# A change to a kernel

A Trainium2 kernel in raw Bass. Each change is traced through the code before it is run; then its result is given, and at the end why.

## The inputs

From the reference program:

~~~python
D_MODEL = 2048
BATCH = 1
SEQ = 256
DEPTH = 1
N_MEM = 256
D_MIX = 2 * D_MODEL
D_SSD = D_MIX // 2
D_SC = D_MIX - D_SSD
SSD_HEADDIM = 64
SSD_HEADS = D_SSD // SSD_HEADDIM
SSD_GROUPS = 4
SSD_STATE = 128
SSD_CONV = 4
SSD_CHUNK = 256
D_XBC = D_SSD + 2 * SSD_GROUPS * SSD_STATE
DT_MIN = 1e-3
DT_MAX = 1e-1
SC_CONV = 3
SC_GROUPS = 16
XA_HEADS = 4
XA_HEADDIM = 128
D_XA = XA_HEADS * XA_HEADDIM
D_FF = ((8 * D_MODEL + 3 * 256 - 1) // (3 * 256)) * 256
NORM_EPS = 1e-5
D_IN_PROJ = D_SSD + D_XBC + SSD_HEADS + 3 * D_SC
IN_SPLITS = [D_SSD,
             D_SSD + D_XBC,
             D_SSD + D_XBC + SSD_HEADS,
             D_SSD + D_XBC + SSD_HEADS + D_SC,
             D_SSD + D_XBC + SSD_HEADS + 2 * D_SC]
D_MIX_2 = D_MODEL
D_POOL = D_MIX_2 // 4
D_HYENA = 3 * D_MIX_2 // 8
D_GMLP = D_MIX_2 - D_POOL - D_HYENA
POOL_WINDOWS = (2, 4, 8, 16)
N_POOL_GROUPS = len(POOL_WINDOWS)
POOL_GROUP_DIM = D_POOL // N_POOL_GROUPS
HYENA_GROUP_DIM = 128
CHUNK = 128
def setup_inputs(seed=0):
    out = dict(first_inputs(seed))
    for name, value in second_inputs(seed + 1).items():
        if name != "x":
            out[name + "_2"] = value
    return out
def setup_inputs(seed=0):
    import zlib
    import numpy as np
    out = dict(_drawn_inputs(seed))
    spreads = {}
    factors = {'ssd_conv_b': 3.171,
     'd_skip': 6.956,
     'ssd_norm': 4.543,
     'sc_norm': 4.616,
     'mem_norm': 8.0,
     'norm_xa': 8.0,
     'norm_ffn': 4.46,
     'pool_b_2': 6.734,
     'hy_short_b_2': 8.0,
     'hy_filt_freq1_2': 8.0,
     'hy_filt_freq2_2': 23.059,
     'gm_ln_g_2': 3.082,
     'gm_ln_b_2': 8.0,
     'ffn_conv_b_2': 5.179,
     'norm_ffn_2': 3.046}
    for name, (base, spread) in spreads.items():
        noise = np.random.default_rng([zlib.crc32(name.encode()), seed]).standard_normal(out[name].shape)
        drawn = base * np.exp(spread * noise) if base else spread * noise
        out[name] = __import__('jax').numpy.asarray(drawn.astype(out[name].dtype))
    for name, factor in factors.items():
        out[name] = (out[name] * factor).astype(out[name].dtype)
    return out
~~~

## The kernel

This version passes the check below. Parts that the changes do not touch are left out, as marked.

~~~python
import concourse.bass as bass
from concourse import mybir
F32 = mybir.dt.float32
F32R = mybir.dt.float32r
ALU = mybir.AluOpType
ACT = mybir.ActivationFunctionType
AX = mybir.AxisListType
D = 2048
FT = 44
UN = 1024
NRAW = 4
NW = 4
# ... lines 13 to 24 left out
for _n, _c in PARAMS:
# ... lines 26 to 30 left out
for _n, _c in [("X1", 8192), ("XG", 8192), ("wh", NW * UN), ("wl", NW * UN), ("A", 13824), ("raw", NRAW * UN), ("hT", 4096),
               ("T", 13 * 256), ("R", 6 * 264), ("RS", 512), ("par", NPAR), ("ident", 128), ("ones", 128), ("gg", 16)]:
# ... lines 33 to 37 left out
        self.n, self.kind, self.i, self.src, self.c = n, kind, i, src, c
        self.groups, self.X, self.w, self.kn, self.ph = groups, X, w, kn, ph
        self.pair = (n + (ph > 2)) % 2 if pair is None else pair
        self.before = self.behind = None
# ... lines 42 to 44 left out
    def wait_ge(self, sem, n):
        if self.passed.get(id(sem), 0) < n:
            self.e.wait_ge(sem, n)
            self.passed[id(sem)] = n
EVAC = ("k", "u", "c", "b", "bc", "xs", "z", "q", "gate", "up", "hv", "hx1", "hx0", "pool", "gu")
CONV = {"c": 3, "bc": 4, "xs": 4, "hv": 3, "hx1": 3, "hx0": 3, "gate2": 3, "up2": 3}
PATTERN = {2: "CCCCCSCC", 3: "SCSCSCSC"}
# ... lines 52 to 57 stand in the diff
        col = Col(len(cols), kind, i, src, c, list(groups), X, w, kn, ph, pair)
        col.before = ([None] + [d for d in cols if d.pair == col.pair])[-1]
        cols.append(col)
        if run:
            units.extend((col, g) for g in col.groups)
        return col
    side = [add("u", 0, "w_sc", 0, range(4), "1", 0, run=False), add("c", 0, "w_sc", 16, range(4), "1", 0, run=False),
            add("b", 0, "w_sc", 8, range(4), "1", 0, pair=2, run=False)]
    units.extend((col, g) for g in range(4) for col in side)
# ... lines 67 to 95 left out
    units.extend((col, 0) for col in wo[0:4])
    for g in range(4):
        units.extend((col, g) for col in side)
# ... lines 99 to 101 left out
    def group(q, ph):
        col = add("G", q, "w_gu", q - 2, (), "1", ph, w=512, pair=4, run=False)
        pattern = PATTERN.get(q, "SCSCSCSC")
        summed = iter(range(pattern.count("S")))
        plain = iter(range(pattern.count("S"), 8))
        for kind in pattern:
# ... lines 108 to 114 left out
    def ffn1(ph, wg, wu, wd, after):
# ... lines 116 to 118 left out
        for q in range(2, 2 + NG):
            col = group(q, ph)
# ... lines 121 to 128 left out
    def sums(c, chunk, ph, high=False):
        return add("t", c, "w_downp", c, [k // 2 for k in chunk[::2]], "F0", ph, w=512, kn=2, pair=c % 2 + 2 * high)
    def ffn2(ph, wg, wu, wd, after):
        done = 0
        for p in range(FT // 2):
            add("gate", 22 + p, wg, p, range(4), "1", ph)
# ... lines 135 to 146 stand in the diff
            add(kind, c, "w_in_2", base + c, range(4), "1", 3)
        if kind == "gv":
            add("gv", 0, "w_gv0", 0, range(8), "1", 3, w=512, kn=2)
            add("gv", 1, "w_gv1", 0, range(4), "1", 3)
# ... lines 151 to 155 left out
    for col in cols:
        mine = [u for u, (c, g) in enumerate(units) if c is col]
        col.first, col.last = mine[0], mine[-1]
    return cols, units
COLS, UNITS = columns()
# ... lines 161 to 167 stand in the diff
        n = len(what)
        if part(u) == "b":
            q = len(nth) // 4
            what += [(c.src, c.c, 2 * g[1]), (c.src, c.c, 2 * g[1] + 1)]
            assert n % NRAW < NRAW - 1
            slot.update({u: n + 1, u + 1: n, u + 2: n, u + 3: n})
# ... lines 174 to 185 stand in the diff
        return [("P2", (j, 0), 1), ("P4", (j, 1), 1), ("P3", (j, 0), 0), ("P8", (j, 1), 0)]
    return {"b": [("P3", ("S", 3), 0), ("P2", (2 * j + 1, 0), 1)],
            "a": [("P1", (2 * j, 0), 0)],
            "c": [("P5", ("S", 0), 0), ("P7", ("S", 2), 1)],
# ... lines 190 to 198 stand in the diff
def convs(col):
    return CONV.get(col.kind + "2" if col.kind in ("gate", "up") and col.ph == 4 else col.kind, 0)
def tables():
    ev = cv = rt = rd = 0
    EV, CV, RT, RD, prev = {}, {}, {}, {}, {}
    last = {}
    taken = {}
    for c in COLS:
        if c.kind in EVAC:
# ... lines 208 to 210 left out
        if c.kind == "r":
            rt += 2
# ... lines 213 to 219 stand in the diff
                          ("S", c.kind in ("c", "b", "bc", "xs", "gate", "up", "hx1", "pool", "gu") or (c.kind == "rn" and c.i))):
            if has:
                prev[what, c.n] = last.get((what, c.n % 2))
                last[what, c.n % 2] = c
        if c.kind in ("r", "rn"):
# ... lines 225 to 228 left out
EVN, CVN, RTN, RDN, PREV = tables()
U_OSC = [[c for c in COLS if c.src == "w_osc"][7].last, [c for c in COLS if c.src == "w_osc"][-1].last]
U_OSSD = [c for c in COLS if c.src == "w_ossd"][-1].last
U_X1 = [max(c.last for c in COLS if c.X == "1" and c.ph == ph) for ph in range(5)]
U_O = [c for c in COLS if c.src == "w_o"][-1].last
U_V = of("v")[0].last
# ... lines 235 to 245 stand in the diff
    def put(s, piece, i):
        at.setdefault(s, []).append((piece, i))
# ... lines 248 to 265 left out
    for c in GROUPS:
# ... lines 267 to 274 left out
        put(U_SUM[c.i] + 2, "gsum1", c)
        put(e + 1, "gsum2", c)
        put(e + 2, "gsum3", c)
        put(e + 2, "gsilu1", c)
# ... lines 279 to 284 stand in the diff
        put(step, "nsq", (0, p))
# ... lines 286 to 295 left out
    for st in range(2):
# ... lines 297 to 305 left out
    for c in COLS:
        e = c.last
        es = max(e + 1, {"u": 13, "c": 13, "b": 14, "hv": U_DOWN[0][-1].last + 8}.get(c.kind, 0))
        if c.kind in ("gate", "up"):
            es = max(es, U_O + 7 if c.ph == 2 else U_OUT2 + 7)
        if c.kind in EVAC:
# ... lines 312 to 332 left out
        if c.kind in ("bc", "xs"):
# ... lines 334 to 371 left out
        if c.kind == "rn":
# ... lines 373 to 379 left out
            if c.i == 7:
# ... lines 381 to 385 left out
                root(e + 4, ni, (0, 1, 1, 3 if ni == 4 else 2))
# ... lines 387 to 395 stand in the diff
                    put(e + 6, "nfin2b", 0)
                    put(e + 6, "nbc2", 0)
                    put(e + 7, "ntr2", 0)
# ... lines 399 to 405 stand in the diff
            if c.groups[0] == 16:
                put(e + 1, "hb", c)
# ... lines 408 to 418 stand in the diff
            s = of("q")[0].last
# ... lines 420 to 429 left out
        if c.kind == "up":
            if convs(c):
                put(es + 1, "conv", c)
            late = 3 if c.i == FT - 1 else 0
            if late:
                put(es + 3, "conv2", c)
            d = 1 + (c.ph == 4 or c.i > 0) + late
# ... lines 437 to 442 stand in the diff
            put(s + 6, "fw3", 0)
# ... lines 444 to 458 left out
        if c.kind in ("hv", "hx1", "hx0"):
# ... lines 460 to 510 left out
OTHER = {"nmm", "nmm2", "ntr", "ntr2", "snt", "bmm", "dt5", "cbm", "ssd0", "ssd3", "sn0", "fz1m", "fz2m", "fhm", "fkm", "ztm", "zfm", "zim",
         "gmm", "pool1", "att0", "att3", "htr", "gtr", "hb"}
# ... lines 513 to 519 stand in the diff
        if broken.get(a, set()) - {"bmm", "fhm"}:
            order += [TWOS if q == 0 else HEAD if q % 4 == 1 else EVEN for q in range(b - a)]
# ... lines 522 to 531 left out
def program(nc, T_):
# ... lines 533 to 544 left out
    XG = at("XG", 8192, F32R)
    Gf = at("Gf", 8192, F32, base="XG")
    raw = at("raw", NRAW * UN)
    wh = at("wh", NW * UN, F32R)
# ... lines 549 to 556 left out
    A = at("A", 13824)
    XM = at("XM", 13824, F32R, base="A")
    pguards = [nc.psum_tensor(f"ps{i}", [128, 512], F32) for i in range(8)]
    banks = [g.__enter__() for g in pguards]
# ... lines 561 to 565 left out
    hi, lo, mm, mm0, hbP = sem("hi"), sem("lo"), sem("mm"), sem("mm0"), sem("hbP")
    evA, evD, evS, cvA, cvV = (sem(n) for n in ("evA", "evD", "evS", "cvA", "cvV"))
    rA, rD, rP = sem("rA"), sem("rD"), sem("rP")
    mh, ml, x1h, x1l = sem("mh"), sem("ml"), sem("x1h"), sem("x1l")
    bsh, bsl, yh, yl, oh, ol, ph, pl, poh, pol, hoh, hol, guh, gul = (sem(n) for n in (
        "bsh", "bsl", "yh", "yl", "oh", "ol", "ph", "pl", "poh", "pol", "hoh", "hol", "guh", "gul"))
    sq, acc, fold, nmm, nsq, nv = (sem(n) for n in ("sq", "acc", "fold", "nmm", "nsq", "nv"))
    sq2, acc2, fold2, nmm2, fA, fv, hA, hP = (sem(n) for n in ("sq2", "acc2", "fold2", "nmm2", "fA", "fv", "hA", "hP"))
# ... lines 574 to 582 left out
    qk, sm, dv, ex, pt, ptc, pv = (sem(n) for n in ("qk", "sm", "dv", "ex", "pt", "ptc", "pv"))
    gs, pr = sem("gs"), sem("pr")
    fP, fV, fl, fsA, fsV = sem("fP"), sem("fV"), sem("fl"), sem("fsA"), sem("fsV")
    zm, zP, zA, zfP, zfA, zfV, zkV, zkG, ziP, ziV, hoV = (sem(n) for n in (
        "zm", "zP", "zA", "zfP", "zfA", "zfV", "zkV", "zkG", "ziP", "ziV", "hoV"))
# ... lines 588 to 595 stand in the diff
        return GD + sum(10 if U_SUM[d.i] else 2 for d in GROUPS[:c.i - 2])
    def P(name, i=0, p=128):
        return par[0:p, POFF[name] + i:POFF[name] + i + 1]
    def a_(off, n, p=128):
        return A[0:p, off:off + n]
    def tile(i, n=1):
        return Tt[:, 256 * i:256 * (i + n)]
    def EVb(c, i=0, n=1):
        return tile(2 * (c.n % 2) + i, n)
    def Sb(c, i=0, n=1):
        return tile(4 + 2 * (c.n % 2) + i, n)
# ... lines 607 to 609 left out
    def hp(q, st):
        return hT[:, 1024 * q + 512 * st:1024 * q + 512 * st + 512]
    def ocol(a, st, n=1):
        return vT[:, 160 + a + st:160 + a + st + n]
    gfin = lambda q: a_(4096 + 512 * q, 512)
    def bank(c, i):
        return banks[2 * c.pair + i]
# ... lines 617 to 630 left out
    Ts = Rt[:, 528:1056].rearrange("p (k n) -> p k n", k=2)[:, :, 3:259]
# ... lines 632 to 644 stand in the diff
        r, what = SLOT[u] % NRAW, part(u)
        if what == "c":
            return Tc
        if what == "d":
# ... lines 649 to 705 left out
    def kt_in(kt):
        return kt if kt < 8 else kt - 36
    def pl_in(kt):
        if kt < 8:
            return kt
        return 2 * (kt // 4) + kt % 4 // 2 + 4 if kt < FT else kt - FT + 8 + 2 * NG
# ... lines 712 to 775 left out
        return banks[4 if ni in (2, 4, 5) else 6]
# ... lines 777 to 791 left out
    def sync(e):
        w = Waits(e)
        def load(n):
            src, a, b = LOADS[n]
# ... lines 796 to 805 left out
        col, g = UNITS[0]
# ... lines 807 to 859 left out
        for st, waits, a, b in ((0, ((outA, 2),), 0, 2), (0, ((outV, 2),), 2, 4), (1, ((outV, 3),), 2, 3), (1, ((outA, 3),), 0, 1),
                                (1, ((outV, 4),), 3, 4)):
# ... lines 862 to 868 left out
    def tensor(e):
# ... lines 870 to 873 left out
        def group(u):
            c, (what, j) = UNITS[u]
            w.wait_ge(lo, halves(u))
# ... lines 877 to 884 stand in the diff
                    elif c.i == 2:
                        w.wait_ge(evD, EVN[GROUPS[0].n - (1 if key in ("P3", "P8") else 2)])
                    elif c.i == 3:
                        if key in ("P2", "P3", "P4", "P8"):
                            w.wait_ge(rD, RDN[GROUPS[0].n + (1 if key in ("P2", "P3") else 2)])
                        else:
                            w.wait_ge(pl, 10)
                    elif key in ("P2", "P3", "P4", "P8"):
                        w.wait_ge(gD, gD0(c) - (2 if U_SUM[c.i - 1] else 0))
                        w.wait_ge(pl, 8 + 2 * (c.i - 2))
                    else:
# ... lines 896 to 903 stand in the diff
                W1, W2 = (ring[:, o + 512 * half:o + 512 * half + 512] for ring in (wh, wl))
                e.matmul(b, xh, W1, start=u == first, stop=False)
                e.matmul(b, xh, W2, start=False, stop=False)
                t = e.matmul(b, xl, W1, start=False, stop=u == last)
# ... lines 908 to 918 stand in the diff
            if u == c.first and c.src == "w_o" and c.i in (1, 2):
                w.wait_ge(ol, 2 * c.i)
            elif u == c.first and c.before:
                p = c.before
                if p.kind == "v":
                    w.wait_ge(vc, 2 * p.i + 2)
                elif p.kind == "gv":
# ... lines 926 to 936 stand in the diff
                w.wait_ge(lo, halves(u))
            st, sp = u == c.first, u == c.last
            if c.src == "w_gv1":
                for kk in range(c.kn):
# ... lines 941 to 943 left out
                    b0 = (u % NW) * UN + kk * c.w
                    W1, W2 = wh[:, b0:b0 + 256], wl[:, b0:b0 + 256]
                    for i in range(2):
                        xh, xl = x[:, i * 128:i * 128 + 128], x[:, 256 + i * 128:384 + i * 128]
                        e.matmul(bank(c, i)[:, 0:256], xh, W1, start=st and kk == 0, stop=False)
# ... lines 949 to 965 stand in the diff
                    t.then_inc(mm0, 1)
            elif c.src == "w_o":
                for kk in [k for k in tiles if k < 4]:
                    X, kx, s, n = xtile(c, kk)
                    w.wait_ge(s, n)
                    xh, xl = X[:, kx * 512:kx * 512 + 256], X[:, kx * 512 + 256:kx * 512 + 512]
                    for i in range(2):
                        b0 = (u % NW) * UN + kk * 256 + 128 * i
# ... lines 974 to 976 left out
            else:
                order = ONE if c.w == 128 else ORDER[u]
                for kk, i, low in order:
# ... lines 980 to 983 left out
                    b0 = (u % NW) * UN + kk * c.w + 128 * i
# ... lines 985 to 999 left out
        def turn(dst, src, n=128, p=128):
            return e.transpose(dst, src, ident[0:p, 0:p])
        for s in STEPS:
# ... lines 1003 to 1020 left out
            for piece, i in PLAN[s]:
# ... lines 1022 to 1074 left out
                if piece == "htr":
# ... lines 1076 to 1078 left out
                    w.wait_ge(rD, RDN[RN[5][7].n])
                    if i > 1:
                        w.wait_ge(htA, 2 * i - 2)
                    for st in range(2):
# ... lines 1083 to 1089 stand in the diff
                    w.wait_ge(bsqV, j + 1)
                    if j > 1:
# ... lines 1092 to 1244 left out
    def scalar(e):
        w = Waits(e)
        def copy(out, in_, scale=1.0):
            return e.activation(out, in_, ACT.Copy, scale=scale)
# ... lines 1249 to 1254 left out
        for s in STEPS:
            for piece, i in PLAN[s]:
# ... lines 1257 to 1345 left out
                if piece == "nrs2":
                    w.wait_ge(nmm2, 2)
                    w.wait_ge(evS, EVN[[c for c in COLS if c.src == "w_up"][-1].n])
                    copy(rsb(3), banks[5][:, 256:512]).then_inc(fA, 1)
                if piece == "hscale":
                    w.wait_ge(x1l, 16 * 3 + i + 1)
                    w.wait_ge(sq, 8 * 4)
                    w.wait_ge(sq2, 16)
                    copy(hk(i), hk(i), P("norm_final", i)).then_inc(hA, 1)
                if piece == "hev":
                    q, st = i
# ... lines 1357 to 1383 stand in the diff
                        for q in range(2):
                            w.wait_ge(og, 2 * q + st + 1)
                            w.wait_ge(nv, 35 + 5 * st)
                            copy(a_(2048 * st + 512 * q, 512), hp(q, st), ocol(14, st)).then_inc(outA, 1)
                    w.wait_ge(outA, 4)
                    e.dma_start(T_["out"][:, 2560:3072], a_(2560, 512)).then_inc(d_out[2], 16)
                if piece == "vcopy":
                    w.wait_ge(*((mm, U_V + 1) if i else (mm0, 1)))
                    w.wait_ge(nv, 10)
                    copy(vv(i), bank(VC, i)[:, :], col_of(1, 4 + i, 1)).then_inc(vc, 1)
                if piece in ("ev", "res"):
                    w.wait_ge(mm, i.last + 1)
# ... lines 1396 to 1528 left out
                if piece == "gsilu":
                    for n in range(2):
                        if convs(i):
                            w.wait_ge(cvV, CVN[i.n] - 1 + n)
                        else:
                            w.wait_ge(evS, EVN[i.n] - 1 + n)
                        e.activation(Sb(i, n), Sb(i, n), ACT.Silu).then_inc(gs, 1)
                if piece == "sb0":
# ... lines 1537 to 1539 left out
                    if i:
                        w.wait_ge(sbV, SBV + 5 * i - 1)
                    for n in range(2):
                        w.wait_ge(x1l, 16 * 2 + 2 * i + n + 1)
                        copy(Rt[:, 264 * n + 3:264 * n + 259], hk(2 * i + n), P("norm_ffn", 2 * i + n)).then_inc(sbA, 1)
# ... lines 1545 to 1550 stand in the diff
                    if i.i == 2:
                        w.wait_ge(pl, 8)
                        w.wait_ge(nrs, 4)
                    copy(gU, gbank(i, "P1")[:, :]).then_inc(gE, 1)
                if piece == "gsilu1":
                    for h, buf in enumerate((gU, gW)):
                        if not U_SUM[i.i]:
                            w.wait_ge(mm, i.last + 1)
                            w.wait_ge(gT, GT + 2 * (i.i - 2))
                            w.wait_ge(pl, 8)
                            w.wait_ge(nrs, 4)
                            src = gbank(i, ("P2", "P4")[h])[:, :]
                        else:
                            w.wait_ge(gD, gD0(i) + 5 + h)
                            src = buf
# ... lines 1566 to 1572 left out
                if piece == "prodh":
                    for n in range(2):
                        kt = 2 * i.i + n
# ... lines 1576 to 1595 left out
                if piece == "fsplit":
                    w.wait_ge(fP, 8)
                    for q in range(2):
                        w.wait_ge(fV, 24 + 2 * i + q)
                        src = (dec[:, 768 * i:768 * i + 768], hf[:, 1536 * i:1536 * i + 768])[q]
# ... lines 1601 to 1643 left out
    def vector(e):
        w = Waits(e)
        def tt(out, a, b, op):
            return e.tensor_tensor(out, a, b, op)
        def ts(out, a, s1, s2, op0, op1=None):
            return e.tensor_scalar(out, a, s1, s2, op0, op1) if op1 is not None else e.tensor_scalar(out, a, s1, s2, op0)
        def stt(out, a, s1, b, op0, op1):
            return e.scalar_tensor_tensor(out, a, s1, b, op0, op1)
        for s in STEPS:
            for piece, i in PLAN[s]:
# ... lines 1654 to 1673 left out
                if piece == "td":
# ... lines 1675 to 1679 left out
                    w.wait_ge(tS, TS + 3 * q + 2)
                    tt(Td[:, 512:1024], raw[:, r + 512:r + 1024], Td[:, 0:512], ALU.subtract).then_inc(tS, 1)
                if piece == "sb1":
                    A11, A21, A12, A22 = (blk(n) for n in range(4))
                    S1, S2, S3, S4 = (blk(4 + n) for n in range(4))
                    w.wait_ge(sbA, SBA + 3 * i + 2)
                    w.wait_ge(sbV, SBV + 5 * i)
                    stt(S1, A21, -1.0, A22, ALU.mult, ALU.subtract).then_inc(sbV, 1)
                    tt(S3, A11, A21, ALU.subtract).then_inc(sbV, 1)
                    w.wait_ge(sbV, SBV + 5 * i + 1)
                    stt(S2, S1, -1.0, A11, ALU.mult, ALU.subtract).then_inc(sbV, 1)
                    w.wait_ge(sbV, SBV + 5 * i + 3)
                    tt(S4, A12, S2, ALU.subtract).then_inc(sbV, 1)
# ... lines 1693 to 1698 stand in the diff
                    tt(gV_, gU, gbank(i, "P6")[:, :], ALU.add).then_inc(gD, 1)
                    w.wait_ge(gD, d + 1)
                    tt(gW, gV_, gbank(i, "P7")[:, :], ALU.add).then_inc(gD, 1)
                if piece == "gsum1":
                    d = gD0(i)
                    w.wait_ge(gD, d + 2)
                    tt(gX, gW, gbank(i, "P5")[:, :], ALU.add).then_inc(gD, 1)
                    tt(gV_, gV_, gbank(i, "P5")[:, :], ALU.add).then_inc(gD, 1)
                if piece in ("gsum2", "gsum3"):
                    d = gD0(i)
                    w.wait_ge(mm, i.last + 1)
                    w.wait_ge(gD, d + 4)
# ... lines 1711 to 2019 left out
                if piece == "prod":
                    c = i
                    gate = COLS[c.n - 1]
                    for n in range(2):
                        kt = 2 * c.i + n
# ... lines 2025 to 2030 left out
                if piece == "prodl":
                    c = i
                    for n in range(2):
                        kt = 2 * c.i + n
# ... lines 2035 to 2078 left out
                if piece == "fsplit":
                    for q in range(2):
                        w.wait_ge(fsA, 4 + 2 * i + q)
                        w.wait_ge(fV, 24 + 2 * i + q)
                        src = (dec[:, 768 * i:768 * i + 768], hf[:, 1536 * i:1536 * i + 768])[q]
# ... lines 2084 to 2226 left out
                if piece == "tsum":
                    w.wait_ge(mm, i.last + 1)
                    first = not i.groups[0]
# ... lines 2230 to 2247 left out
                if piece == "ores":
                    c = i
                    w.wait_ge(mm, c.last + 1)
                    for st in range(2):
                        p = [d for d in U_DOWN[1] if d.c == c.c and d.n < c.n]
                        if p:
                            w.wait_ge(rD, RDN[p[-1].n] - 1 + st)
                        else:
                            w.wait_ge(htA, 2 * c.c + st + 1)
                        tt(hp(c.c, st), hp(c.c, st), bank(c, st)[:, :], ALU.add).then_inc(rD, 1)
# ... lines 2258 to 2265 stand in the diff
                    tt(ocol(8, 0, 2), ocol(0, 0, 2), ocol(2, 0, 2), ALU.add).then_inc(fv, 1)
                    w.wait_ge(fv, 9)
                    tt(ocol(8, 0, 2), ocol(8, 0, 2), ocol(4, 0, 2), ALU.add).then_inc(fv, 1)
                    w.wait_ge(fv, 10)
                    ts(ocol(8, 0, 2), ocol(8, 0, 2), MEAN, EPS[6], ALU.mult, ALU.add).then_inc(fv, 1)
# ... lines 2271 to 2276 stand in the diff
                        w.wait_ge(nv, t0 + 1)
# ... lines 2278 to 2281 left out
                        stt(u, y, v, y, ALU.mult, ALU.mult).then_inc(nv, 1)
                        w.wait_ge(nv, t0 + 4)
                        stt(y, u, 1.5, y, ALU.add, ALU.mult).then_inc(nv, 1)
# ... lines 2285 to 2291 stand in the diff
        e.memset(Rt[:, :], 0.0).then_inc(s_ones, 1)
        def add(out, a, b, op=ALU.add):
            return e.tensor_tensor(out, a, b, op)
        for s in STEPS:
            for piece, i in PLAN[s]:
                if piece == "nsq" and 0 < i[1] < 7:
# ... lines 2298 to 2300 left out
                    w.wait_ge(sq, 8 * no(ni) + p + 1)
# ... lines 2302 to 2306 left out
                if piece == "nsq2" and 0 < i < 7:
                    a0 = tile(10, 2)
                    w.wait_ge(sq2, 2 * i + 2)
                    w.wait_ge(acc2, i - 1)
                    add(a0, a0, EVb(RN[4][i], 0, 2)).then_inc(acc2, 1)
                    if i == 6:
                        w.wait_ge(acc2, 6)
                        add(a0[:, 0:256], a0[:, 0:256], a0[:, 256:512]).then_inc(acc2, 1)
                if piece == "hscale":
# ... lines 2316 to 2321 stand in the diff
                        w.wait_ge(cvV, CVN[p.n])
                    else:
                        w.wait_ge(s_ones, 2)
                    for n in range(2):
                        w.wait_ge(evS, EVN[i.n] - 1 + n)
                        add(Rb(i, n)[:, 3:259], Sb(i, n), Uo[n], ALU.mult).then_inc(cG, 1)
                if piece == "bmul":
                    for n in range(2):
                        w.wait_ge(evS, EVN[i.n] - 1 + n)
                        w.wait_ge(cvV, CVN[COLS[i.n - 1].n] - 1 + n)
                        if i.i:
                            w.wait_ge(bsl, 2 * i.i)
                        add(Vo[n], Sb(i, n), Co[n], ALU.mult).then_inc(bG, 1)
# ... lines 2335 to 2375 left out
def kernel(**inputs):
# ... lines 2377 to 2381 left out
    I = {k: np.asarray(v) for k, v in inputs.items()}
# ... lines 2383 to 2395 left out
    arr = {}
    arr["w_zx"] = pack(w_in[:, 0:5120])
    wd = np.zeros((2048, 128), f)
# ... lines 2399 to 2407 left out
        arr[n] = pack(I[n][0])
    for n in ("w_gate", "w_up"):
        arr[n] = pack(I[n][0][:, 0:1024])
    gu = np.stack([I[n][0][:, 1024:5632].reshape(16, 128, 9, 512) for n in ("w_up", "w_gate")], axis=3)
    arr["w_gu"] = np.ascontiguousarray(gu.transpose(2, 0, 1, 3, 4)).reshape(9, 16, 128, 1024)
    arr["w_in_2"] = pack(I["w_in_2"][0][:, 0:3584])
    arr["w_gv0"] = pack(I["w_in_2"][0][:, 3584:4096], 512, 2)
    arr["w_gv1"] = pack(I["w_in_2"][0][:, 4096:4352])
    arr["w_out_2"] = pack(I["w_out_2"][0])
# ... lines 2417 to 2422 stand in the diff
    arr["xT"] = fm(I["x"][0])
    arr["memT"] = fm(I["mem"][0])
    v = I["mem"][0]
    arr["mtok"] = np.ascontiguousarray(v.reshape(2, 128, 2048).transpose(1, 0, 2)).reshape(128, 4096)
# ... lines 2427 to 2457 left out
    tt = np.linspace(0.0, 1.0, 256, dtype=f)[:, None]
# ... lines 2459 to 2464 left out
    arr["f_w2"] = np.tile(arr["f_w2"], (1, 2))
# ... lines 2466 to 2477 left out
~~~

## The check

Each version is built for the chip and then run in the instruction-level simulator with its race detector on. The run must end, and the outputs must be finite and agree with the reference within bounds. A version can fail by a data race, a semaphore race, a deadlock, NaN or inf, wrong values, a read of memory that it has not written, or a refusal by the build. The simulator fills memory that was never written with NaN and refuses most reads of bytes that still belong to an earlier tile.

## Change 1, to the kernel above

~~~diff
--- before.py
+++ after.py
@@ -52,6 +52,8 @@
 NG = 9
 NS = 4
 SUMS_AT = (5, 8, 11, 18)
+DOWN = ["SCSS"] * 4 + ["CCSCSC"]
+SEVEN = [(1,2,3,)] * 4 + [(1,2,)]
 def columns():
     cols, units = [], []
     def add(kind, i, src, c, groups, X, ph, w=256, kn=4, pair=None, run=True):
@@ -135,12 +137,24 @@
             add("up", 22 + p, wu, p, range(4), "1", ph)
             while done < 4 and chunks[done][-1] < 2 * p:
                 turned("o", chunks[done], wd, ph)
+                seven(done, ph)
                 done += 1
         turned("o", chunks[4], wd, ph)
+        seven(4, ph)
         turned("on", chunks[5], wd, after)
     def turned(kind, chunk, wd, ph):
-        for c in range(4):
-            add(kind, c, wd, c, [k // 2 for k in chunk[::2]], "F1", ph, w=512, kn=2, pair=c if c > 1 else None)
+        for c in (2, 3):
+            add(kind, c, wd, c, [k // 2 for k in chunk[::2]], "F1", ph, w=512, kn=2, pair=2 if kind == "o" and c == 2 else 3 if kind == "o" and chunk[0] < 32 else None)
+    def seven(q, ph):
+        col = add("D", q, "w_downg", 0, (), "F1", ph, w=512, pair=5, run=False)
+        summed, plain = iter(SEVEN[q]), iter([p for p in range(len(DOWN[q])) if p not in SEVEN[q]])
+        for kind in DOWN[q]:
+            if kind == "S":
+                p = 4 * q + next(summed)
+                units.extend((col, (part, p)) for part in "bacd")
+            else:
+                p = 4 * q + next(plain)
+                units.extend((col, ("C", k)) for k in (2 * p, 2 * p + 1))
     ffn1(2, "w_gate", "w_up", "w_down", 3)
     for kind, base, n in (("hv", 8, 3), ("hx1", 5, 3), ("gv", 14, 0), ("hx0", 2, 3), ("pool", 0, 2), ("gu", 11, 3)):
         for c in range(n):
@@ -161,7 +175,7 @@
 NU = len(UNITS)
 def part(u):
     c, g = UNITS[u]
-    return g[0] if c.kind == "G" else None
+    return g[0] if c.kind in "GD" else None
 def loads():
     what, slot, free, nth = [], {}, [], {}
     for u, (c, g) in enumerate(UNITS):
@@ -174,12 +188,13 @@
             nth.update({v: q for v in range(u, u + 4)})
             free += [(u + 1, 3 * q + 1), (u + 1, 3 * q + 3)]
         elif part(u) in (None, "C"):
-            what.append((c.src, c.c, g[1] if c.kind == "G" else g - 9 if c.src == "w_down" else g))
+            what.append((c.src, c.c, g[1] if c.kind in "GD" else g - 9 if c.src == "w_down" else g))
             slot[u] = n
             free.append((u, 0))
     return what, slot, free, nth
 LOADS, SLOT, FREE, NTH = loads()
 GROUPS = [c for c in COLS if c.kind == "G"]
+SEVENS = [c for c in COLS if c.kind == "D"]
 def jobs(u):
     c, (what, j) = UNITS[u]
     if what == "C":
@@ -190,9 +205,9 @@
             "d": [("P6", ("S", 1), 0), ("P4", (2 * j + 1, 1), 1)]}[what]
 ENDS = {}
 for _u in range(NU):
-    if UNITS[_u][0].kind == "G":
+    if UNITS[_u][0].kind in "GD":
         for _key, _, _ in jobs(_u):
-            _c = UNITS[_u][0].i
+            _c = UNITS[_u][0].n
             ENDS[_c, _key] = (ENDS.get((_c, _key), (_u,))[0], _u)
 def of(kind):
     return [c for c in COLS if c.kind == kind]
@@ -213,7 +228,7 @@
             rd += 2
         if c.kind == "rn":
             rd += 2 if c.src == "w_o" else 4
-        if c.kind == "t" or c.kind in ("o", "on") and c.c < 2:
+        if c.kind in ("t", "o", "on"):
             rd += 2
         EV[c.n], CV[c.n], RT[c.n], RD[c.n] = ev, cv, rt, rd
         for what, has in (("EV", c.kind in EVAC or c.kind == "r" or (c.kind == "rn" and c.ph == 3)), ("R", convs(c)),
@@ -235,11 +250,15 @@
 U_O0 = [c for c in COLS if c.src == "w_o"][0].first
 U_DOWN = [[c for c in COLS if c.src in w] for w in (("w_downp", "w_down"), ("w_down_2",))]
 U_SUM = {c.i: max([u for u in range(c.first, c.last) if part(u) == "d"], default=None) for c in GROUPS}
+U_SEVEN = {c.i: max(u for u in range(c.first, c.last) if part(u) == "d") for c in SEVENS}
+SUMMED = sorted({UNITS[u][1][1] for u in range(NU) if part(u) == "b" and UNITS[u][0].kind == "D"})
 U_OUT2 = [c for c in COLS if c.src == "w_out_2"][-1].last
 SSD0 = {}
 def slot_reader(f, kt):
     if kt < 16:
         return U_O if f == 0 else U_OUT2
+    if f and kt - 16 < 8 * len(SEVENS):
+        return SEVENS[(kt - 16) // 8].last
     return [c for c in U_DOWN[f] if c.groups[0] * c.kn <= kt - 16 < (c.groups[-1] + 1) * c.kn][-1].last
 def schedule():
     at = {}
@@ -279,6 +298,16 @@
         put(e + 3, "gprod", c)
         put(e + 4, "gtr", c)
         put(e + 5, "gsplit", c)
+    for c in SEVENS:
+        put(U_SEVEN[c.i] + 1, "dsum0", c)
+        put(U_SEVEN[c.i] + 2, "dsum1", c)
+        put(c.last + 1, "dsum2", c)
+        put(c.last + 2, "dsum3", c)
+        put(c.last + 3, "dadd", c)
+        if c.i == 4:
+            for q in range(2):
+                put(c.last + 5, "osq", q)
+                put(c.last + 6, "ogain", q)
     for k, step in enumerate((0, 0, 1, 1, 3, 3, 4, 4, 5, 6, 6, 7)):
         put(step, "xgain", 4 + k)
     for p, step in enumerate((2, 2, 3, 4, 5, 5, 6, 7)):
@@ -387,9 +416,9 @@
                 if c.src == "w_out_2":
                     for q in range(4):
                         put(e + 14 + 8 * (q // 2), "htr", q)
-                    for q in range(2):
+                    for q in range(4):
                         for st in range(2):
-                            put(e + 15 + 2 * q + st, "hev", (q, st))
+                            put(e + 15 + 2 * (q % 2) + 8 * (q // 2) + st, "hev", (q, st))
                     put(e + 16, "gload", 0)
                 if c.ph == 3:
                     put(e + 5, "nfin2", 0)
@@ -399,7 +428,7 @@
                     put(e + 8, "nrs2", 0)
                     for k in range(16):
                         put(e + 8 + k // 2, "hscale", k)
-        if c.kind in ("o", "on") and c.c < 2:
+        if c.kind == "o" or c.kind == "on" and c.c < 3:
             put(e + 1, "ores", c)
         if c.kind == "t":
             put(e + 1, "tsum", c)
@@ -408,11 +437,11 @@
                 put(e + 2, "hadd", c)
         if c.kind == "on":
             if c.c < 3:
-                put(e + (2 if c.c < 2 else 1), "osq", c)
-                put(e + (3 if c.c < 2 else 2), "ogain", c)
+                put(e + 2, "osq", 2)
+                put(e + 3, "ogain", 2)
             if c.c == 2:
-                put(e + 2, "opre", 0)
-                put(e + 3, "opart", 0)
+                put(e + 3, "opre", 0)
+                put(e + 4, "opart", 0)
             if c.c == 3:
                 put(e + 1, "ofin", c)
         if c.kind == "v":
@@ -437,6 +466,9 @@
             put(es + d, "prod", c)
             put(es + d + 1, "prodh", c)
             put(es + d + 2, "prodl", c)
+            if c.ph == 4 and c.i - FT // 2 in SUMMED:
+                put(es + d + 1, "ds1", c)
+                put(es + d + 2, "ds2", c)
         if c.kind == "gate" and c.i == 0:
             s = U_O + 1
             put(s, "fload", 0)
@@ -513,7 +545,7 @@
 def unit_orders():
     broken = {s + 1: {piece for piece, i in PLAN[s]} & OTHER for s in STEPS if s >= 0}
     starts = sorted({0, *(s for s, other in broken.items() if other and s < NU),
-                     *(u for u in range(1, NU) if UNITS[u - 1][0].src in ("w_v", "w_o", "w_down_2", "w_downp", "w_gv1", "w_gu") and
+                     *(u for u in range(1, NU) if UNITS[u - 1][0].src in ("w_v", "w_o", "w_down_2", "w_downp", "w_gv1", "w_gu", "w_downg") and
                        UNITS[u][0].src != UNITS[u - 1][0].src)})
     order = []
     for a, b in zip(starts, starts[1:] + [NU]):
@@ -588,8 +620,8 @@
     vg_s, lnV, lnA, lnG, gP, gV, ug, um = (sem(n) for n in ("vg", "lnV", "lnA", "lnG", "gP", "gV", "ug", "um"))
     pV, pP, p2V = (sem(n) for n in ("pV", "pP", "p2V"))
     htP, htA, og, outA, outV = (sem(n) for n in ("htP", "htA", "og", "outA", "outV"))
-    tS, gE, gD, gT, sbA, sbV = ex, sm, dv, qk, pt, ptc
-    TS, GE, GD, GT, SBA, SBV = 8, 16, 16, 4, 4, 4
+    tS, gE, gD, gT, sbA, sbV, dG = ex, sm, dv, qk, pt, ptc, acc2
+    TS, GE, GD, GT, SBA, SBV, DG = 8, 16, 16, 4, 4, 4, 7
     def gE0(c):
         return GE + sum(3 if U_SUM[d.i] else 2 for d in GROUPS[:c.i - 2])
     def gD0(c):
@@ -632,13 +664,23 @@
     twos = lambda v: v.rearrange("p (k n) -> p k n", k=2)
     sums = [tile(0, 2)] + [a_(o, 512) for o in (9728, 10240, 10752, 11264, 11776, 12288, 12800)]
     Sx = lambda j: XM[:, 3584 + 1024 * j:4608 + 1024 * j]
+    dU, dV, dW, dX = (a_(11776 + 512 * i, 512) for i in range(4))
+    Sy = lambda p: [XM[:, o:o + 1024] for o in (9728, 10752, 6144)][SEVEN[min(p // 4, 4)].index(p - 4 * min(p // 4, 4))]
+    dblk = lambda n: tile(8, 2)[:, 128 * n:128 * n + 128]
     F2 = lambda k: XG[:, 512 * (k % 16):512 * (k % 16) + 1024].rearrange("p (k n) -> p k n", k=2)
     def gbank(c, key):
         if c.i == 2:
             gate, up = [d for d in COLS if d.kind in ("gate", "up") and d.ph == 2][-2:]
             return {"P2": bank(gate, 0), "P4": bank(gate, 1), "P3": bank(up, 0), "P8": bank(up, 1),
                     "P1": banks[4], "P6": banks[5], "P5": banks[6], "P7": banks[7]}[key]
+        if c.kind == "D":
+            b = 2 * (c.n % 2)
+            return banks[{"P1": b, "P6": b + 1, "P5": 2 - b, "P7": 3 - b, "P2": 4, "P3": 5, "P4": 6, "P8": 7}[key]]
         return banks[{"P1": 0, "P6": 1, "P5": 2, "P7": 3, "P2": 4, "P3": 5, "P4": 6, "P8": 7}[key]]
+    def dE0(c):
+        return GE + sum(3 if U_SUM[d.i] else 2 for d in GROUPS) + c.i
+    def dD0(c):
+        return gD0(GROUPS[-1]) + 10 + 8 * c.i
     def tbank(c, m):
         return banks[m if c.i == 2 else 4 + m]
     def source(u):
@@ -877,8 +919,17 @@
             o = (u % NW) * UN
             for key, (k, h), half in jobs(u):
                 b = gbank(c, key)[:, :]
-                first, last = ENDS[c.i, key]
-                if u == first:
+                first, last = ENDS[c.n, key]
+                if u == first and c.kind == "D":
+                    if key in ("P2", "P3", "P4", "P8"):
+                        w.wait_ge(rD, RDN[c.n - (2 if key in ("P2", "P3") or c.i == 4 else 1)])
+                        if c.i == 4:
+                            w.wait_ge(gD, dD0(c))
+                    else:
+                        w.wait_ge(evD, EVN[c.n - 3])
+                        if c.i == 4 and COLS[c.n - 1].pair == (c.n + (key in ("P5", "P7"))) % 2:
+                            w.wait_ge(rD, RDN[c.n - 1])
+                elif u == first:
                     if c.i == 2 and key in ("P1", "P6", "P5", "P7"):
                         w.wait_ge(fV, 35)
                         w.wait_ge(fl, 6)
@@ -896,8 +947,13 @@
                         pair = 0 if key in ("P1", "P6") else 1
                         w.wait_ge(rD, RDN[[d for d in COLS if d.kind in ("r", "t") and d.n < c.n and d.pair == pair][-1].n])
                 if k == "S":
-                    w.wait_ge(sbV, SBV + 5 * j + 5)
-                    xh, xl = (Sx(j)[:, p + 128 * h:p + 128 * h + 128] for p in (0, 512))
+                    m = NS + SUMMED.index(j) if c.kind == "D" else j
+                    w.wait_ge(sbV, SBV + 5 * m + 5)
+                    S = Sy(j) if c.kind == "D" else Sx(j)
+                    xh, xl = (S[:, p + 128 * h:p + 128 * h + 128] for p in (0, 512))
+                elif c.kind == "D":
+                    w.wait_ge(pl, pl_in(FT + k) + 1)
+                    xh, xl = (XG[:, 512 * (k % 16) + p + 128 * h:512 * (k % 16) + p + 128 * h + 128] for p in (0, 256))
                 else:
                     w.wait_ge(x1l, 16 * c.ph + k + 1)
                     xh, xl = (X1[:, 512 * k + p + 128 * h:512 * k + p + 128 * h + 128] for p in (0, 256))
@@ -908,11 +964,15 @@
             t.then_inc(mm, 1)
         def unit(u, tiles=range(8), halves_=(0, 1)):
             c, g = UNITS[u]
-            if c.kind == "G":
+            if c.kind in "GD":
                 return group(u)
             if u == c.first and c.behind and U_SUM[c.behind.i]:
                 w.wait_ge(gE, gE0(c.behind) + 1)
                 w.wait_ge(gD, gD0(c.behind) + (4 if c.pair % 2 else 1))
+            if u == c.first and c.n > 1 and c.n < len(COLS) and "D" in (COLS[c.n - 1].kind, COLS[c.n - 2].kind):
+                d = [d for d in SEVENS if d.n < c.n][-1]
+                w.wait_ge(gE, dE0(d) + 1)
+                w.wait_ge(gD, dD0(d) + (1 if c.n == d.n + 1 else 4))
             if u == c.first and c.kind == "t" and c.pair > 1:
                 w.wait_ge(fV, 35)
                 w.wait_ge(fl, 6)
@@ -926,11 +986,8 @@
                     w.wait_ge(vg_s, 2 * p.i + 2)
                 elif p.kind == "dt":
                     w.wait_ge(dtV, 1)
-                elif p.kind in ("r", "rn", "t"):
+                elif p.kind in ("r", "rn", "t", "o", "on"):
                     w.wait_ge(rD, RDN[p.n])
-                elif p.kind in ("o", "on"):
-                    if p.c < 2:
-                        w.wait_ge(rD, RDN[p.n])
                 else:
                     w.wait_ge(evD, EVN[p.n])
             if u > 1:
@@ -949,17 +1006,22 @@
                         e.matmul(bank(c, i)[:, 0:256], xh, W2, start=False, stop=False)
                         t = e.matmul(bank(c, i)[:, 0:256], xl, W1, start=False, stop=sp and kk == c.kn - 1)
             elif c.w == 512:
-                goes = c.kind in ("o", "on") and c.c > 1
+                if u == c.first and c.pair > 1 and c.kind in ("o", "on"):
+                    d = [d for d in SEVENS if d.n < c.n]
+                    if d:
+                        w.wait_ge(gD, dD0(d[-1]) + 8)
+                    else:
+                        w.wait_ge(htA, 8)
                 for kk in range(c.kn):
                     X, kx, s, n = xtile(c, g * c.kn + kk)
                     w.wait_ge(s, n)
                     b0 = (u % NW) * UN + kk * 512
                     for i in halves_:
                         xh, xl = (X[:, kx * 512 + o + 128 * i:kx * 512 + o + 128 * i + 128] for o in (0, 256))
-                        e.matmul(bank(c, i)[:, :], xh, wh[:, b0:b0 + 512], start=not goes and st and kk == 0, stop=False)
+                        e.matmul(bank(c, i)[:, :], xh, wh[:, b0:b0 + 512], start=st and kk == 0, stop=False)
                         e.matmul(bank(c, i)[:, :], xh, wl[:, b0:b0 + 512], start=False, stop=False)
                         t = e.matmul(bank(c, i)[:, :], xl, wh[:, b0:b0 + 512], start=False,
-                                     stop=sp and kk == c.kn - 1 and (not goes or c.kind == "on"))
+                                     stop=sp and kk == c.kn - 1)
                 if u == NU - 1 and halves_[-1] == 0:
                     t.then_inc(mm0, 1)
                 if u == U_V and halves_[-1] == 0:
@@ -1083,7 +1145,7 @@
                         b = banks[4 + 2 * (i % 2) + st]
                         for n in range(4):
                             t = e.matmul(b[:, 128 * n:128 * n + 128], hk(4 * i + n)[:, 128 * st:128 * st + 128], ident[:, :],
-                                         start=n == 0, stop=i < 2 and n == 3, is_transpose=True)
+                                         start=n == 0, stop=n == 3, is_transpose=True)
                     t.then_inc(htP, 1)
                 if piece == "bmm":
                     j = i.i
@@ -1357,27 +1419,25 @@
                     w.wait_ge(htP, q + 1)
                     w.wait_ge(x1l, 16 * 4 + 4 * q + 4)
                     w.wait_ge(sq, 8 * 4 + 2 * q + 2)
-                    copy(hp(q, st), banks[4 + 2 * q + st][:, :]).then_inc(htA, 1)
+                    copy(hp(q, st), banks[4 + 2 * (q % 2) + st][:, :]).then_inc(htA, 1)
                 if piece == "osq":
                     for st in range(2):
-                        if i.c < 2:
-                            w.wait_ge(rD, RDN[i.n] - 1 + st)
-                            src = hp(i.c, st)
+                        if i < 2:
+                            w.wait_ge(dG, DG + 4 * (len(SEVENS) - 1) + 2 * i + st + 1)
                         else:
-                            w.wait_ge(mm, i.last + 1)
-                            src = bank(i, st)[:, :]
-                        if i.c:
-                            w.wait_ge(sq, 39 + 2 * i.c + st)
-                        e.activation(tile(8 + 2 * st, 2), src, ACT.Square, accum_out=ocol(2 * i.c, st)).then_inc(sq, 1)
+                            w.wait_ge(rD, RDN[COLS[-2].n] - 1 + st)
+                        if i:
+                            w.wait_ge(sq, 39 + 2 * i + st)
+                        e.activation(tile(8 + 2 * st, 2), hp(i, st), ACT.Square, accum_out=ocol(2 * i, st)).then_inc(sq, 1)
                 if piece == "opre":
                     w.wait_ge(s_ones, 1)
                     w.wait_ge(nv, 30)
                     e.activation(vT[:, 8:9], ones[:, 0:1], ACT.Sqrt)
                 if piece == "ofin":
                     for st in range(2):
-                        w.wait_ge(*((mm, NU) if st else (mm0, 2)))
+                        w.wait_ge(rD, RDN[i.n] - 1 + st)
                         w.wait_ge(sq, 45 + st)
-                        e.activation(tile(8 + 2 * st, 2), bank(i, st)[:, :], ACT.Square, accum_out=ocol(6, st)).then_inc(sq, 1)
+                        e.activation(tile(8 + 2 * st, 2), hp(3, st), ACT.Square, accum_out=ocol(6, st)).then_inc(sq, 1)
                         w.wait_ge(sq, 47 + st)
                         w.wait_ge(fv, 11)
                         e.activation(ocol(12, st), ocol(6, st), ACT.Sqrt, bias=ocol(8, st), scale=MEAN).then_inc(nsq, 1)
@@ -1545,6 +1605,15 @@
                 if piece == "sb2":
                     w.wait_ge(sbV, SBV + 5 * i + 4)
                     copy(twos(Sx(i)[:, 0:512]), Ts).then_inc(sbA, 1)
+                if piece == "ds2":
+                    m = NS + SUMMED.index(i.i - FT // 2)
+                    w.wait_ge(sbV, SBV + 5 * m + 4)
+                    copy(Sy(i.i - FT // 2)[:, 0:512], tile(8, 2)).then_inc(sbA, 1)
+                if piece == "dsum0":
+                    w.wait_ge(mm, U_SEVEN[i.i] + 1)
+                    if i.i:
+                        w.wait_ge(dG, DG + 4 * i.i)
+                    copy(dU, gbank(i, "P1")[:, :]).then_inc(gE, 1)
                 if piece == "gsum0":
                     w.wait_ge(mm, U_SUM[i.i] + 1)
                     w.wait_ge(gT, GT + 2 * (i.i - 2))
@@ -1693,6 +1762,40 @@
                 if piece == "sb2":
                     w.wait_ge(sbA, SBA + 3 * i + 3)
                     tt(twos(Sx(i)[:, 512:1024]), Ts, twos(Sx(i)[:, 0:512].bitcast(F32)), ALU.subtract).then_inc(sbV, 1)
+                if piece == "ds1":
+                    m = NS + SUMMED.index(i.i - FT // 2)
+                    A11, A21, A12, A22 = (Sb(i, n)[:, 128 * h:128 * h + 128] for n in range(2) for h in range(2))
+                    S1, S2, S3, S4 = (dblk(n) for n in range(4))
+                    w.wait_ge(pr, kt_in(2 * i.i + 1) + 1)
+                    w.wait_ge(sbA, SBA + 3 * NS + m - NS)
+                    w.wait_ge(sbV, SBV + 5 * m)
+                    stt(S1, A21, -1.0, A22, ALU.mult, ALU.subtract).then_inc(sbV, 1)
+                    tt(S3, A11, A21, ALU.subtract).then_inc(sbV, 1)
+                    w.wait_ge(sbV, SBV + 5 * m + 1)
+                    stt(S2, S1, -1.0, A11, ALU.mult, ALU.subtract).then_inc(sbV, 1)
+                    w.wait_ge(sbV, SBV + 5 * m + 3)
+                    tt(S4, A12, S2, ALU.subtract).then_inc(sbV, 1)
+                if piece == "ds2":
+                    m = NS + SUMMED.index(i.i - FT // 2)
+                    w.wait_ge(sbA, SBA + 3 * NS + m - NS + 1)
+                    tt(Sy(i.i - FT // 2)[:, 512:1024], tile(8, 2), Sy(i.i - FT // 2)[:, 0:512].bitcast(F32), ALU.subtract).then_inc(sbV, 1)
+                if piece == "dsum0":
+                    d = dD0(i)
+                    w.wait_ge(gE, dE0(i) + 1)
+                    tt(dV, dU, gbank(i, "P6")[:, :], ALU.add).then_inc(gD, 1)
+                    w.wait_ge(gD, d + 1)
+                    tt(dW, dV, gbank(i, "P7")[:, :], ALU.add).then_inc(gD, 1)
+                if piece == "dsum1":
+                    d = dD0(i)
+                    w.wait_ge(gD, d + 2)
+                    tt(dX, dW, gbank(i, "P5")[:, :], ALU.add).then_inc(gD, 1)
+                    tt(dV, dV, gbank(i, "P5")[:, :], ALU.add).then_inc(gD, 1)
+                if piece in ("dsum2", "dsum3"):
+                    d = dD0(i)
+                    w.wait_ge(mm, i.last + 1)
+                    w.wait_ge(gD, d + 4)
+                    for buf, key in ((dU, "P2"), (dW, "P4")) if piece == "dsum2" else ((dV, "P3"), (dX, "P8")):
+                        tt(buf, buf, gbank(i, key)[:, :], ALU.add).then_inc(gD, 1)
                 if piece == "gsum0":
                     d = gD0(i)
                     w.wait_ge(gE, gE0(i) + 1)
@@ -2258,8 +2361,8 @@
                 if piece == "ogain":
                     w.wait_ge(d_b2, 96)
                     for st in range(2):
-                        w.wait_ge(sq, 41 + 2 * i.c + st)
-                        tt(hp(i.c, st), hp(i.c, st) if i.c < 2 else bank(i, st)[:, :], gfin(i.c), ALU.mult).then_inc(og, 1)
+                        w.wait_ge(sq, 41 + 2 * i + st)
+                        tt(hp(i, st), hp(i, st), gfin(i), ALU.mult).then_inc(og, 1)
                 if piece == "opart":
                     w.wait_ge(sq, 46)
                     w.wait_ge(fv, 8)
@@ -2271,6 +2374,9 @@
                 if piece == "ofin":
                     for st in range(2):
                         v, u, y, t0 = ocol(10, st), ocol(12, st), ocol(14, st), 30 + 5 * st
+                        w.wait_ge(*((mm, NU) if st else (mm0, 2)))
+                        w.wait_ge(rD, RDN[[d for d in U_DOWN[1] if d.c == 3 and d.n < i.n][-1].n])
+                        tt(hp(3, st), hp(3, st), bank(i, st)[:, :], ALU.add).then_inc(rD, 1)
                         w.wait_ge(sq, 47 + st)
                         w.wait_ge(fv, 11)
                         stt(v, ocol(6, st), MEAN, ocol(8, st), ALU.mult, ALU.add).then_inc(nv, 1)
@@ -2285,7 +2391,7 @@
                         w.wait_ge(nv, t0 + 5)
                         w.wait_ge(og, 5 + st)
                         ts(a_(2048 * st + 1024, 512), hp(2, st), y, None, ALU.mult).then_inc(outV, 1)
-                        stt(a_(2048 * st + 1536, 512), bank(i, st)[:, :], y, gfin(3), ALU.mult, ALU.mult).then_inc(outV, 1)
+                        stt(a_(2048 * st + 1536, 512), hp(3, st), y, gfin(3), ALU.mult, ALU.mult).then_inc(outV, 1)
     def gpsimd(e):
         w = Waits(e)
         e.memset(ones[:, :], 1.0).then_inc(s_ones, 1)
@@ -2316,6 +2422,13 @@
                     w.wait_ge(hA, i + 1)
                     w.wait_ge(nrs, 5)
                     add(hk(i), hk(i), rsb(4), ALU.mult).then_inc(hP, 1)
+                if piece == "dadd":
+                    w.wait_ge(htA, 4)
+                    for n, buf, q, st in ((5, dU, 0, 0), (6, dW, 0, 1), (7, dV, 1, 0), (8, dX, 1, 1)):
+                        w.wait_ge(gD, dD0(i) + n)
+                        if i.i:
+                            w.wait_ge(dG, DG + 4 * i.i)
+                        add(hp(q, st), hp(q, st), buf).then_inc(dG, 1)
                 if piece == "cmul":
                     p = PREV["R", i.n]
                     if p:
@@ -2417,6 +2530,8 @@
     arr["w_gate_2"] = pack(I["ffn_w_up_2"][0][:, 0:5632])
     arr["w_val_2"] = pack(I["ffn_w_up_2"][0][:, 5632:])
     arr["w_down_2"] = pack(I["ffn_w_down_2"][0], 512, 2)
+    dg = I["ffn_w_down_2"][0][:, 0:1024].reshape(44, 128, 2, 512)
+    arr["w_downg"] = np.ascontiguousarray(dg[:, :, ::-1]).reshape(1, 44, 128, 1024)
     arr["gfin"] = np.ascontiguousarray(I["norm_final_2"]).reshape(1, 2048)
     def fm(x):
         return np.ascontiguousarray(x.T.reshape(-1, 128, 256).transpose(1, 0, 2)).reshape(128, -1)
~~~

### Trace

1. The hunks, in diff order.
 - `DOWN`, `SEVEN`: four columns of pattern "SCSS" and one of "CCSCSC"; summed pairs 1,2,3 (four times) and 1,2.
 - `turned` keeps output columns 2 and 3 only. `seven` adds column kind "D", source `w_downg`, pair 5. `part`, `loads`, `ENDS` and `SEVENS` admit "D", and `ENDS` is keyed by `c.n`.
 - `tables`: each `o`/`on` column adds 2 to `rd`.
 - `U_SEVEN`, `SUMMED`, `slot_reader`; plan entries dsum0..3, dadd, osq, ogain, ds1, ds2; hev for four q; ores for every `o` column and for `on` with c.c < 3.
 - Semaphore `dG = acc2`, base 7. Buffers dU..dX at A 11776..13824; Sy at 9728, 10752 and 6144; dblk in tiles 8-9. `gbank` for D: P1/P6/P5/P7 in banks 0-3, P2/P3/P4/P8 in 4-7.
 - Tensor waits in `group` and `unit`; o columns now start with `start=st`; every htr closes its group.
 - Scalar, vector and gpsimd pieces; `hp(2)` and `hp(3)` replace PSUM reads at the end. Host array `w_downg` has its halves swapped.

2. Pair coverage. For q=0, `4*q + next(summed)` gives 1,2,3 and plain gives 0. q=3 gives 13,14,15 and 12. q=4 gives 17,18 and 16,19,20,21. That is 22 pairs, 44 K tiles, each once. `SUMMED` has 14 entries.

3. Does each D sum reach the right output? C units put weight half 1 in P2 (tokens 0) and P4 (tokens 1), and half 0 in P3 and P8. With `dg[:, :, ::-1]`, half 1 is output columns 0..511. dadd sends dU (P2) to (0,0), dW (P4) to (0,1), dV (P3) to (1,0), dX (P8) to (1,1). These agree. The chains dV=P1+P6, dW=dV+P7, dX=dW+P5, dV+=P5 match the forms of gsum0 and gsum1.

4. Semaphore counts.
 - `acc2`: nsq2 increments for i=1..6 and once more at i=6, so 7 = DG; dadd adds 4 per column, always on gpsimd.
 - `sbV`: ds1 adds 4 and ds2 adds 1, so 5 per m. S2 waits +1, S4 waits +3, the scalar copy +4, `group` +5. `sbA`: 12 for four sb passes, then one per ds2, matching `SBA + 3 * NS + m - NS`.
 - `gD`: dsum0 2, dsum1 2, dsum2 2, dsum3 2, so 8, matching `8 * c.i`. dadd waits 5,6,7,8 in the order written. `gE`: one per column, matching `+ c.i`.

5. Can a later ds2 overwrite an Sy that PE still reads? Pair 5 reuses pair 1's slot. If chunks are eight tiles, as `slot_reader` suggests, D0 follows up p=4, and ds1 for pair 5 waits on `pr` for up p=5, whose data come from a later PE unit. The TensorE page of the Trainium skill says matmuls start and complete in program order, so D0's reads are over.

6. PSUM entry to D. With n = c.n, the o columns are n-2 (banks 4,5) and n-1 (banks 6,7); P2/P3 wait `RDN[c.n - 2]`, P4/P8 wait `RDN[c.n - 1]`. P1/P6/P5/P7 wait `EVN[c.n - 3]`, the up column. For i=4, column n-1 is on banks 0-3 and the parity test adds `RDN[c.n - 1]`; banks 6,7 are covered by `dD0(c)`, all eight sums of D3. The entry is guarded.

7. PSUM exit from D. The next column takes pair `c.n % 2`, the P1/P6 banks, and waits `dE0+1` and `dD0+1`. The one after waits `dD0+4`, after both P5 reads. This guards columns after D; it says nothing about D's own units.

8. When may dsum0 read P1? The scalar lines are `w.wait_ge(mm, U_SEVEN[i.i] + 1)` and `copy(dU, gbank(i, "P1")[:, :])`. The question is whether `U_SEVEN` is truly the last d unit. Its line is `max(u for u in range(c.first, c.last) if part(u) == "d")`. `col.last = mine[-1]`, so `c.last` is itself a unit of the column, and `range` leaves it out.

9. Run it for D0, with F = c.first. "SCSS" with parts "bacd" gives:
 - S pair 1: b F, a F+1, c F+2, d F+3.
 - C pair 0: F+4, F+5.
 - S pair 2: b F+6, a F+7, c F+8, d F+9.
 - S pair 3: b F+10, a F+11, c F+12, d F+13 = c.last.
 The range stops at F+12, so `U_SEVEN[0] = F+9`, not F+13. The same holds for D1, D2 and D3. D4, "CCSCSC", ends in two C units: its last d is F+13 and c.last is F+15, so it is right. The G patterns "SCSCSCSC" and "CCCCCSCC" also end in C, so the same range form finds their last d.

10. What does that permit? dsum0 is planned at step F+10 and its scalar copy runs once mm reaches F+10, with units through F+9 complete. Unit F+11 (`"a": [("P1", (2 * j, 0), 0)]`) still accumulates into P1; `ENDS[c.n, "P1"]` is (F+1, F+11), so the stop flag is at F+11. Vector dsum0 then reads P6, written again by F+13, and P7, written again by F+12. dsum1 at step F+11 reads P5, written again by F+12.

11. Does another wait keep PE back or the readers later? In `group`, waits on bank readers stand under `if u == first`, so at F+11 P1 gets none. What remains are `lo` for the split weights, `sbV` for S operands and `x1l`/`pl` for plain ones. `pl` concerns products ready before D0 began, and `sbV` for pair 3 was met by its ds2. Before its copy, dsum0 for i=0 waits on mm alone. dsum1 waits only `gD, d + 2`; the first mm wait on `i.last + 1` comes in dsum2, after all four of these reads.

12. Could the weight split order them by accident? Scalar and vector also prepare the ring, and the steps of those pieces are in left-out lines. With NW = 4 ring slots a split ahead of its unit is normal, so the splits of F+11 and F+12 can precede dsum0 in queue order. Then nothing orders PE's P1 write against the scalar read. If a split happened to come after the read, the sums would on a chip instead miss pair 3's contribution to P1, since no later read repairs dU..dX.

13. How severe is it? The PSUM page of the Trainium skill says two engines on one bank and quadrant at once raise a collision, and colliding reads mostly return wrong data. P1 is one full bank written by TensorE and read whole by ScalarE, so the unordered pair is a bank conflict as well as a read of an unfinished sum.

14. The remaining places. hev and htr: q=2,3 waits `htA` 2 and 4 at step +22, with the earlier hev pieces at +15..+18, so they are met. osq thresholds 41,42 and 43,44 follow 40 and fit `39 + 2 * i + st`. ofin waits both mm and the last rD of column 3 before adding. Most of the earlier users of A 6144 and 9728+ and of tiles 8-9 are in left-out lines.

15. Ranking. The fault at `U_SEVEN` is in columns D0 to D3 and is met first at D0, long before outputs are compared. The reader is released four units early while PE still writes those banks. The detector should report a data race in PSUM. A pass would need an ordering that the printed waits do not give.

Verdict before the run: it fails with a data race (chance of passing: 5 in 100).

### Result

The version failed with a data race.

~~~text
PsumBankConflict: PSUM bank conflict (core 0): Activation READ(ps2) and the earlier PE WRITE(ps2) both use PSUM bank 2, partitions 0-31, and nothing orders them: the earlier instruction is PE instruction #10545 and engine Activation is only synchronized with PE instructions through #10536.
Prior Instruction I-13877 :  PE Matmult out=[dt.float32@ps2_set:[[512, 128], [1, 512]]] in=[dt.float32r@wh_54_set+3072:[[4096, 128], [1, 512]], dt.float32r@XG_51_set+3328:[[8192, 128], [1, 128]]] start_tensor_calc=False stop_tensor_calc=True tile_size=(128, 128) tile_position=(0, 0)  update:S[mm]++1
Current Instruction I-27760 : ACT Activation out=[dt.float32@A_63_set+11776:[[13824, 128], [1, 512]]] in=[dt.float32@ps2_set:[[512, 128], [1, 512]], 0, 1, 0] func=ActivationFunctionType.Copy  update:S[sm]++1
~~~

## Trying a fix

Steps 9 and 10 found this: ps2 is P1 of an odd-numbered D column. Nine matmuls, 10537 to 10545, are units F+10 and F+11; 10536 ends F+9. Widening the range alone would put dsum2 before dsum1, a deadlock; moving the plain pair last avoids that.

~~~diff
--- before.py
+++ after.py
@@ -53,5 +53,5 @@
 NS = 4
 SUMS_AT = (5, 8, 11, 18)
-DOWN = ["SCSS"] * 4 + ["CCSCSC"]
+DOWN = ["SSSC"] * 4 + ["CCSCSC"]
 SEVEN = [(1,2,3,)] * 4 + [(1,2,)]
 def columns():
~~~

With "SSSC" the last d is F+11 and c.last is F+13, so the range finds it; P1, P6, P7 and P5 are finished by then, and dsum1 still precedes dsum2. Counts, pairs and first bank uses stay. The new risk is three summed pairs in a row through the raw ring and Tc/Td, whose schedule is partly left out; two in a row existed before. A second fault hidden by the first remains possible. Chance of passing: 70 in 100.

The patched version failed with a data race.

~~~text
PsumBankConflict: PSUM bank conflict (core 0): DVE READ(ps6) and the earlier PE WRITE(ps6) both use PSUM bank 6, partitions 0-31, and nothing orders them: the earlier instruction is PE instruction #11872 and engine DVE is only synchronized with PE instructions through #11860. Two engines may not access one 2048-byte PSUM bank within the same 32-partition quadrant at the same time, reads included and whether or not their bytes overlap (here partitions 0-127 on PE and 0-127 on DVE): the bank is one single-ported RAM per partition and the hardware does not arbitrate. On trn2 the NEFF runs to completion and NRT reports TRAINIUM_NC_ERROR_TYPE_PSUM_COLLISION (NRT_EXEC_COMPLETED_WITH_ERR, code 1004), a colliding read can return corrupted data and a colliding Activation or DVE write is mostly dropped; measured for every pairing of a PE write, an Activation read or write and a DVE read or write in one block, clean across quadrants and across banks. Order the two with a semaphore wait, or put them on different banks. (neuron-cc's scheduler fences such pairs, in a pass concourse does not run; T
~~~

### A second try, on top of the first

The first fault is gone: no ps2 report remains, and another conflict that it hid now shows. DVE reads ps6 while PE writes it. `gbank` tests `c.i == 2` before it looks at `c.kind`, so column D2 falls into the mapping meant for G2: P1, P6, P5, P7 become banks 4 to 7, and P2, P4, P3, P8 take banks of phase-2 columns. D2 opens with b (6 matmuls), a (3), then P5 (3): the twelfth writes bank 6, as 11872 lies 12 past 11860. The likely reader is `ores` of the o column just before, c = 3 on pair 3, synchronized through its own end. `group` guards D's P5 with `EVN[c.n - 3]`, not with that column's `rD`. The change let D columns into `gbank`; the test must name kind G. `tbank` serves G only.

~~~diff
--- before.py
+++ after.py
@@ -670,5 +670,5 @@
     F2 = lambda k: XG[:, 512 * (k % 16):512 * (k % 16) + 1024].rearrange("p (k n) -> p k n", k=2)
     def gbank(c, key):
-        if c.i == 2:
+        if c.kind == "G" and c.i == 2:
             gate, up = [d for d in COLS if d.kind in ("gate", "up") and d.ph == 2][-2:]
             return {"P2": bank(gate, 0), "P4": bank(gate, 1), "P3": bank(up, 0), "P8": bank(up, 1),
~~~

D2 now takes the D mapping, with P5 in banks 0 to 3 and P2, P3, P4, P8 in 4 to 7, as the waits in `group` and `unit` assume; G2 keeps its own. No count or buffer changes. D2 to D4 and the final columns come after the reported point, so a further fault there, or an early user of A 6144 or tiles 8 and 9 in left-out lines, could still show. Chance of passing: 66 in 100.

The patched version passed the check.

The run confirms both patches together; neither was shown passing alone, and the patched version was not run on a chip. No summed product is given up: in D0 to D3 the plain pair (0, 4, 8 or 12) merely moves last. "First bank uses stay" is false for P8, which only C units write: its first write moves from F+4 to F+12, still behind its own waits. That the reader of bank 6 was `ores` is inferred from the counts, since the printed message does not name the instruction. "The test must name kind G" is too strong, since testing for kind D first would do as well. That `tbank` serves G alone rests on left-out lines. `U_SEVEN` and `U_SUM` still exclude `c.last`, safe only while patterns end in "C".

## Why change 1 failed

The rule comes from the code: dsum0 and dsum1 may read P1, P6, P7 and P5 only after the last unit that writes them. Before the change every pattern searched this way, the G ones, ended in "C", so leaving out `c.last` cost nothing.

The second rule: every branch of a bank map has to suit each column kind that reaches it, because the waits assume its banks. Before the change only G columns had jobs that used `gbank`, so `c.i == 2` could only mean G2.

A chip could be harmed by either, since nothing keeps the accesses apart: the skill's PSUM page gives `PSUM_COLLISION` and mostly wrong read data for two engines in one bank and quadrant at once. At dsum0 the sum is unfinished as well.

The trace in hindsight. The forecast was right. Steps 8 to 11 decided it; the report that nothing orders 10545 and the read settles step 12's doubt about unseen splits, which rested on left-out lines.

Step 1, "P1/P6/P5/P7 in banks 0-3", is false for D2: `if c.i == 2` is tested first, so these use banks 4-7 and P2/P4/P3/P8 use the gate/up banks.

Step 6, "The entry is guarded", is false for D2: P5 and P7, in banks 6 and 7, wait only for `EVN[c.n - 3]`, not for `RDN[c.n - 1]`. The first try's run met this in bank 6.

Step 7, "This guards columns after D", is false for D2: `dD0+1` and `dD0+4` precede the dsum2 and dsum3 reads of the gate/up banks. No run reported that likely conflict; the patched version removes it with the same line.

To carry over. When a new unit pattern reuses a "last summing unit" search, check whether the pattern can end in that unit and whether the range includes it. When a new column kind enters a shared bank map, run every index through the branches in order.
